# A change to a kernel

A Trainium2 kernel in raw Bass. Each change is traced through the code before it is run; then its result is given, and at the end why.

## The inputs

From the reference program:

~~~python
D_MODEL = 1024
BATCH = 1
SEQ = 1024
DEPTH = 2
QBLOCK = 128
WINDOW = 128
EPS = 1e-6
ROPE_THETA = 10000.0
MLA_HEADS = D_MODEL // 128
MLA_Q_RANK = D_MODEL // 4
MLA_KV_RANK = D_MODEL // 8
MLA_NOPE = 64
MLA_ROPE = 32
MLA_V = 64
SWA_HEADS = D_MODEL // 128
SWA_KV_HEADS = SWA_HEADS // 4
SWA_HEAD_DIM = 64
FOX_HEADS = D_MODEL // 64
FOX_HEAD_DIM = 64
FOX_WIDTH = FOX_HEADS * FOX_HEAD_DIM
FORGET_BIAS_INIT = 2.0
EVEN_WIDTH = MLA_HEADS * MLA_V + SWA_HEADS * SWA_HEAD_DIM
EVEN_SPLITS = (MLA_Q_RANK, MLA_KV_RANK, MLA_ROPE, SWA_HEADS * SWA_HEAD_DIM,
               SWA_KV_HEADS * SWA_HEAD_DIM, SWA_KV_HEADS * SWA_HEAD_DIM, EVEN_WIDTH)
ODD_SPLITS = (FOX_WIDTH, FOX_WIDTH, FOX_WIDTH, FOX_HEADS, FOX_WIDTH)
N_EVEN = (DEPTH + 1) // 2
N_ODD = DEPTH // 2
DEPTH_2 = 1
MIX_WIDTH = D_MODEL
MLSTM_WIDTH = D_MODEL // 2
MLSTM_HEADS = 4
MLSTM_HEAD_DIM = MLSTM_WIDTH // MLSTM_HEADS
CHUNK = 64
CONV_WIDTH = 4
POOL_WIDTH = MIX_WIDTH - MLSTM_WIDTH
MEM_LEN = 256
def setup_inputs(seed=0):
    out = dict(first_inputs(seed))
    for name, value in second_inputs(seed + 1).items():
        if name != "x":
            out[name + "_2"] = value
    return out
def setup_inputs(seed=0):
    import zlib
    import numpy as np
    out = dict(_drawn_inputs(seed))
    spreads = {}
    factors = {'e_g_in': 3.056,
     'e_g_q_a': 8.0,
     'e_g_kv_a': 8.0,
     'e_sinks': 36.514,
     'b_i_2': 64.0,
     'head_norm_g_2': 4.912,
     'router_bias_2': 2.912,
     'ln_moe_b_2': 2.853,
     'o_g_in': 8.0,
     'o_b_f': 5.364,
     'pool_scale_2': 3.677}
    for name, (base, spread) in spreads.items():
        noise = np.random.default_rng([zlib.crc32(name.encode()), seed]).standard_normal(out[name].shape)
        drawn = base * np.exp(spread * noise) if base else spread * noise
        out[name] = __import__('jax').numpy.asarray(drawn.astype(out[name].dtype))
    for name, factor in factors.items():
        out[name] = (out[name] * factor).astype(out[name].dtype)
    return out
~~~

## The kernel

This version passes the check below. Parts that the changes do not touch are left out, as marked.

~~~python
from contextlib import ExitStack
import concourse.bass as bass
from concourse import mybir
F32 = mybir.dt.float32
BF16 = mybir.dt.bfloat16
I32 = mybir.dt.int32
U32 = mybir.dt.uint32
ALU = mybir.AluOpType
ACT = mybir.ActivationFunctionType
AXX = mybir.AxisListType.X
MUL, ADD, SUB, MAX, MIN = ALU.mult, ALU.add, ALU.subtract, ALU.max, ALU.min
S = 1024
# ... lines 13 to 18 left out
BIG = 1e30
# ... lines 20 to 25 left out
MSC = 96.0 ** -0.5
SCALE_M = 128.0 ** -0.5
C_ID = 0
C_MQ = 128
# ... lines 30 to 37 left out
C_N = 904
# ... lines 39 to 42 left out
KW = 256
class Event:
    def __init__(self, sem, base=0):
        self.sem, self.base, self.n = sem, base, 0
# ... lines 47 to 60 left out
    def wait_ge(self, event, value):
        if value > self.seen.get(id(event), 0):
            self.eng.wait_ge(event.sem, event.base + value)
            self.seen[id(event)] = value
class Chain:
    def __init__(self, eng, sem):
        self.eng, self.sem, self.n = eng, sem, 0
# ... lines 68 to 70 left out
    def done(self):
        self.eng.wait_ge(self.sem, self.n)
def program(nc, x, positions, e_g_in, e_w_in, e_g_q_a, e_w_q_up, e_g_kv_a, e_w_kv_up, e_sinks, e_w_out,
# ... lines 74 to 78 left out
    with ctx:
        def event(name):
            return Event(ctx.enter_context(nc.semaphore(name)))
        vec, act, pe, pool, sync = nc.vector, nc.scalar, nc.tensor, nc.gpsimd, nc.sync
        A = ctx.enter_context(nc.sbuf_tensor("arena", [128, 52920], F32))
        PS = ctx.enter_context(nc.psum_tensor("banks", [128, 4096], F32))
        identb = ctx.enter_context(nc.sbuf_tensor("identb", [128, 128], BF16))
        maskq = ctx.enter_context(nc.sbuf_tensor("maskq", [128, 128], BF16))
# ... lines 87 to 107 left out
        XB = [area(4 * KW) for _ in range(3)]
        SCR = area(60 * KW)
        CST = area(C_N)
        ST = area(528)
        WF = area(8 * 36).rearrange("p (k c) -> p k c", k=8)
        ident = CST[:, C_ID:C_ID + 128]
        def scr(kb, words):
            return SCR[:, int(kb * KW):int(kb * KW) + words]
        def bank(b, n=1):
            return PS[:, 512 * b:512 * (b + n)]
        def cols(buf, t):
            return buf[:, :, 128 * t:128 * t + 128]
        def tiled(buf, k):
            return buf.rearrange("p (k c) -> p k c", k=k)
        st_at = [0]
        def stats(n):
            a = st_at[0]
            st_at[0] += n
            assert st_at[0] <= 528
            return ST[:, a:a + n]
        def mm(o, a, b, start, stop):
            return pe.matmul(o, a, b, start=start, stop=stop)
        def tr(o, a):
            return pe.transpose(o, a, ident)
        d_w = [event(f"weights_{i}_landed") for i in range(4)]
        w_at = {}
        def weights(name, slot, parts):
            d_w[slot].n += 16 * parts
            w_at[name] = (d_w[slot], d_w[slot].n)
            return WR[slot]
        def landed(eng, name):
            eng.wait_ge(*w_at[name])
        wA = tiled(weights("latents", 0, 1)[:, 0:8 * 416], 8)
        w1 = weights("up", 1, 3)
        wqk, wkv = tiled(w1[:, 0:1536], 2), w1[:, 1536:2560]
        w_g1 = tiled(weights("gates of mla", 2, 1), 8)
        VM = tiled(WR[3], 8)
        w_sq = tiled(weights("queries of swa", 0, 1), 8)
        w_skv = tiled(weights("keys of swa", 1, 1)[:, 0:2048], 8)
        w_g2 = tiled(weights("gates of swa", 2, 1), 8)
        w_o1 = [tiled(weights("out 1a", 3, 1), 8), tiled(weights("out 1b", 0, 1), 8)]
        fw = [tiled(weights(f"fox {p}", (1, 3)[p % 2], 4), 8) for p in range(8)]
        w_o2 = [tiled(weights("out 2a", 3, 1), 8), tiled(weights("out 2b", 1, 1), 8)]
        turns = (0, 2, 3, 1)
        mw = [tiled(weights(f"mix {h}", turns[h], 4), 8) for h in range(4)]
        w_pin = tiled(weights("pools", 0, 1), 8)
        w_pmix = tiled(weights("pool mix", 2, 1)[:, 0:512], 4)
        w_o3 = [tiled(weights("out 3a", 3, 1), 8), tiled(weights("out 3b", 1, 1), 8)]
        wx = [tiled(weights(f"memory {j}", turns[j], 1), 8) for j in range(4)]
        wq = [tiled(weights(f"cross {j}", turns[j], 1), 8) for j in range(2)]
        w_o4 = [tiled(weights("out 4a", 3, 1), 8), tiled(weights("out 4b", 1, 1), 8)]
        wgu = [tiled(weights(f"expert {e}", turns[e % 4], 2), 8) for e in range(16)]
        c_v = event("vector_step")
        c_a = event("scalar_step")
        V = Waits(vec)
        C = Waits(act)
        P = Waits(pe)
        G = Waits(pool)
        Y = Waits(sync)
        vs = Chain(vec, c_v.sem)
        cs = Chain(act, c_a.sem)
        sq_done, eps_done, pow_done = event("squares_summed"), event("variance"), event("root")
        xn_done, x_turned = event("tile_normed"), event("tile_turned")
        ht_a, ht_v = event("turned_out_by_act"), event("turned_out_by_dve")
        proj_done, res_done = event("projected"), event("added")
        d_x = [event(f"x_landed_{i}") for i in range(3)]
        d_sx = [event(f"x_stored_{i}") for i in range(3)]
        d_sn = [event(f"normed_stored_{i}") for i in range(2)]
        d_c = event("constants_landed")
        d_pos = event("positions_landed")
        d_g = event("gains_landed")
        const_done = event("constants_cast")
# ... lines 180 to 198 left out
        cosT = tiled(w1[:, 2560:2816], 8)
        sinT = tiled(w1[:, 2816:3072], 8)
        CQT, CKVT, KPT = OT[:, 6:8, :], w1[:, 3072:4096], OT[0:32, 4, :]
# ... lines 202 to 216 left out
        def sp_entry():
            wi = e_w_in[0]
            load(XB[0], x[0][0:128, :], d_x[0])
            load(GN, row(e_g_in[0]), d_ge)
            load(CST, cst[:, 0:C_N], d_c)
            load(XB[1], x[0][128:256, :], d_x[1])
            load_k(wA, wi[:, 0:416], d_w[0])
            load(posi[:, :], positions[0].rearrange("(t p) -> p t", p=128), d_pos)
            load(XB[2], x[0][256:384, :], d_x[2])
# ... lines 226 to 229 left out
            for t in range(3, NT):
                Y.wait_ge(xn_done, t - 2)
                load(XB[t % 3], x[0][128 * t:128 * t + 128, :], d_x[t % 3])
# ... lines 233 to 241 left out
        def dve_constants():
            V.wait_ge(d_c, 16)
            vec.tensor_copy(identb[:, :], ident).then_inc(const_done.sem, 1)
            vec.tensor_copy(maskq[:, :], CST[:, C_MQ:C_MQ + 128]).then_inc(const_done.sem, 1)
        def dve_angles_1():
# ... lines 247 to 250 left out
            for t in range(NT):
                vs(vec.tensor_scalar(ang3[:, t, :], CST[:, C_IF:C_IF + 16], posf[:, t:t + 1], None, MUL))
            vs.done()
            vs(vec.tensor_scalar(kk, ang, 1.0 / TWO_PI, MAGIC, MUL, ADD))
        def dve_angles_2():
# ... lines 256 to 261 left out
            vs(vec.tensor_scalar(sa, ang, -3.1415925, 3.1415925, MAX, MIN))
# ... lines 263 to 268 left out
            vec.tensor_scalar(kk, kk, -3.1415925, 3.1415925, MAX, MIN).then_inc(angles_done.sem, 1)
# ... lines 270 to 322 left out
        def act_entry_squares(t):
            C.wait_ge(d_x[t % 3], 16 * (t // 3 + 1))
            C.wait_ge(x_turned, 2 * t - 2)
            act.activation(XN[t % 2], XB[t % 3], ACT.Square, scale=1.0 / 32.0,
                           accum_out=ent[t % 3][:, 0:1]).then_inc(sq_done.sem, 1)
        def act_entry():
            act_entry_squares(0)
            act_entry_squares(1)
            for i in range(NT + 2):
                if i >= 2:
# ... lines 333 to 336 left out
                    act.activation(cn[:, 0:256], lb[:, 0:256], ACT.Square, scale=1.0 / 16.0, accum_out=s[:, 0:1])
                    act.activation(cn[:, 256:384], lb[:, 256:384], ACT.Square, scale=128.0 ** -0.5,
                                   accum_out=s[:, 1:2]).then_inc(lat_sq.sem, 1)
                if i < NT:
                    C.wait_ge(x_turned, 2 * i + 1)
                    act.activation(HT[:, 0:4, 128 * i:128 * i + 128], tiled(bank(4), 4), ACT.Copy).then_inc(ht_a.sem, 1)
# ... lines 343 to 349 left out
        def dve_entry_norm(t):
            V.wait_ge(pow_done, t + 1)
            vec.scalar_tensor_tensor(XN[t % 2], XB[t % 3], ent[t % 3][:, 2:3], GN, MUL, MUL).then_inc(xn_done.sem, 1)
# ... lines 353 to 406 left out
        QT8 = tiled(scr(0, 8192), 8)
        KA = [scr(32 + 4 * i, 1024) for i in range(4)]
# ... lines 409 to 417 left out
        def pe_queries():
            meet(P, entry_over)
            landed(P, "up")
            for i in range(NT + 1):
                if i < NT:
                    P.wait_ge(v_out, i - 1)
                    sb, gb = bank(2 * (i % 2), 2), bank(6 + i % 2)
                    for n in range(2):
                        for k in range(2):
                            mm(sb[:, 512 * n:512 * n + 384], CQT[:, k, 128 * i:128 * i + 128],
                               wqk[:, k, 384 * n:384 * n + 384], k == 0, k == 1)
                    mm(gb, CKVT[:, 128 * i:128 * i + 128], wkv[:, 512:1024], True, True).then_inc(q_proj.sem, 1)
                if i == NT:
                    P.wait_ge(v_out, NT)
                    for j in range(4):
                        pe_mla_first(j)
                if i >= 1:
                    t = i - 1
                    P.wait_ge(q_roped, t + 1)
                    P.wait_ge(qt_a, t)
                    P.wait_ge(qt_v, t)
                    for half in range(2):
                        tb = bank(4 + half)
                        for j in range(4):
                            h = 4 * half + j
                            m = tr(tb[0:96, 128 * j:128 * j + 128], QTOK[t % 2][:, 96 * h:96 * h + 96])
                        m.then_inc(q_turned.sem, 1)
        def act_queries():
            meet(C, entry_over)
            for i in range(NT + 1):
                if i < NT:
                    C.wait_ge(q_proj, i + 1)
# ... lines 450 to 456 stand in the diff
                    C.wait_ge(q_turned, 2 * t + 1)
                    act.activation(QT8[0:96, 0:4, 128 * t:128 * t + 128], tiled(bank(4)[0:96, :], 4),
                                   ACT.Copy).then_inc(qt_a.sem, 1)
        def dve_queries():
            meet(V, entry_over)
            for i in range(NT + 1):
                if i < NT:
                    V.wait_ge(v_out, i + 1)
                    q3 = tiled(QTOK[i % 2][:, 0:768], 8)[:, :, 64:96]
                    tmp = tiled(QTOK[i % 2][:, 768:1024], 8)
                    co = cosT[:, i:i + 1, :].to_broadcast([128, 8, 32])
                    s0 = sinT[:, i:i + 1, 0:16].to_broadcast([128, 8, 16])
                    s1 = sinT[:, i:i + 1, 16:32].to_broadcast([128, 8, 16])
                    vs(vec.tensor_tensor(tmp[:, :, 0:16], q3[:, :, 16:32], s0, MUL))
                    vs(vec.tensor_tensor(tmp[:, :, 16:32], q3[:, :, 0:16], s1, MUL))
                    vs.done()
                    vs(vec.tensor_tensor(q3, q3, co, MUL))
                    vs.done()
                    vec.tensor_tensor(q3, q3, tmp, ADD).then_inc(q_roped.sem, 1)
                if 1 <= i <= 4:
                    vec.tensor_copy(KA[i - 1][64:96, :], KPT).then_inc(kpe_done.sem, 1)
                if i >= 1:
                    t = i - 1
                    V.wait_ge(q_turned, 2 * t + 2)
                    vec.tensor_copy(QT8[0:96, 4:8, 128 * t:128 * t + 128],
                                    tiled(bank(5)[0:96, :], 4)).then_inc(qt_v.sem, 1)
        at8 = [stats(8) for _ in range(6)]
        s_done, mx_done, ex_done = event("scores"), event("row_max"), event("exponentials")
        p_turned, pt_a, pt_v = event("weights_turned"), event("turned_weights_by_act"), event("turned_weights_by_dve")
        pv_done, gr_done, og_done = event("weighted_values"), event("gates_by_sums"), event("gated")
        f_pe, f_a, gate_done = event("filler_projected"), event("filler_out"), event("gate_ready")
        class Pairs:
            def __init__(self, pairs, units, gates, weights, turned_weights, gates_by_sums, gates_turned):
                self.n = 8 * pairs
                self.weights, self.PT = weights, turned_weights
                self.GR, self.GRT = gates_by_sums, gates_turned
                self.s, self.mx, self.ex = s_done.block(2 * self.n), mx_done.block(2 * self.n), ex_done.block(2 * self.n)
# ... lines 494 to 521 left out
            def turned(self, eng, key):
                eng.wait_ge(p_turned, self.t + self.turn[key] + 1)
        def pe_turn(st, i, h):
            t = i % 8
            P.wait_ge(ex_done, st.ex + 2 * i + h + 1)
            for c in range(1 + t // 4):
                tb = st.bank_free(("p", i, h, c))
                for j in range(min(4, t + 1 - 4 * c)):
                    b = 4 * c + j
                    m = tr(tb[:, 128 * j:128 * j + 128], st.weights(i, h)[:, 128 * b:128 * b + 128])
                m.then_inc(p_turned.sem, 1)
        def turned_out(st, eng, i, h):
            t, m = i % 8, i % 4
            for c in range(1 + t // 4):
                key = ("p", i, h, c)
                if st.by_act(key) == (eng is C):
                    w = min(4, t + 1 - 4 * c)
                    st.turned(eng, key)
# ... lines 540 to 570 left out
        def act_pairs(st, exponentials, filler):
            for s in range(st.n + 1):
                if s < st.n:
                    exponentials(s)
                if s >= 1:
                    for dst, src in turned_out(st, C, s - 1, 0):
                        act.activation(dst, src, ACT.Copy).then_inc(pt_a.sem, 1)
                filler(s)
                if s >= 1:
                    for dst, src in turned_out(st, C, s - 1, 1):
                        act.activation(dst, src, ACT.Copy).then_inc(pt_a.sem, 1)
                    if s % 4 == 0 and st.by_act(("o", s // 4 - 1)):
                        st.turned(C, ("o", s // 4 - 1))
                        C.wait_ge(og_done, st.og + s // 4 - 1)
                        act.activation(st.GRT, bank(5), ACT.Copy).then_inc(pt_a.sem, 1)
        def dve_pairs(st, largest, gate, gate_ready, filler):
            for s in range(st.n + 2):
                if s < st.n:
                    largest(s)
                if 1 <= s <= st.n:
                    i = s - 1
                    p, t, a8 = i // 8, i % 8, at8[i % 6]
                    V.wait_ge(ex_done, st.ex + 2 * i + 2)
                    vs(vec.reciprocal(a8[:, 4:6], a8[:, 2:4]))
                    V.wait_ge(gate_done, gate_ready(p, t))
                    if i >= 4:
                        st.turned(V, ("o", i // 4 - 1))
                    vs.done()
                    vec.tensor_tensor(tiled(st.GR[:, i % 4, :], 2), tiled(gate(p, t), 2),
                                      a8[:, 4:6].rearrange("p (h c) -> p h c", c=1).to_broadcast([128, 2, 64]),
                                      MUL).then_inc(gr_done.sem, 1)
                if s >= 2 and (s - 2) % 4 == 3:
                    g = (s - 2) // 4
                    V.wait_ge(pv_done, st.pv + g + 1)
                    st.emptied(V, ("o", g))
                    vec.tensor_tensor(OT[:, g // 2, 512 * (g % 2):512 * (g % 2) + 512], bank(6), st.GRT, MUL).then_inc(og_done.sem, 1)
                if 1 <= s <= st.n:
                    for h in range(2):
                        for dst, src in turned_out(st, V, s - 1, h):
                            vec.tensor_copy(dst, src).then_inc(pt_v.sem, 1)
                    if s % 4 == 0 and not st.by_act(("o", s // 4 - 1)):
                        st.turned(V, ("o", s // 4 - 1))
                        V.wait_ge(og_done, st.og + s // 4 - 1)
                        vec.tensor_copy(st.GRT, bank(4)).then_inc(pt_v.sem, 1)
                filler(s)
        OG = [stats(128) for _ in range(2)]
        GE = [XB[2][:, 0:256], XB[2][:, 256:512]]
        def act_gate(src, u, free):
            C.wait_ge(gate_done, free)
            act.activation(GE[u % 2][:, 0:128], src, ACT.Tanh, scale=0.5).then_inc(f_a.sem, 1)
        def dve_gate(dst, src, u, f):
            V.wait_ge(f_a, f)
# ... lines 623 to 628 stand in the diff
        MLA_BANKS = (6, 7, 0, 1)
        MLA_UNITS = [("g", 0), ("g", 1), ("k", 0), ("g", 2), ("k", 1)] + [("g", t) for t in range(3, 8)]
        MLA_STEPS = ((0,), (1,), (2, 3), (4, 5), (6,), (7,), (8,), (9,))
        def mla_bank(q, u):
            if q == 0:
                return bank(MLA_BANKS[u % 4])
            return bank(6 if MLA_UNITS[u][0] == "k" else 7)
        def mla_gates(u):
            return len([x for x in MLA_UNITS[:max(u, 0)] if x[0] == "g"])
        def pe_mla_unit(q, u):
            kind, n = MLA_UNITS[u]
            if kind == "k":
                m = mm(mla_bank(q, u), wkv[:, 128 * q:128 * q + 128], CKVT[:, 512 * n:512 * n + 512], True, True)
            else:
                landed(P, "gates of mla")
                for k in range(NK):
                    m = mm(mla_bank(q, u)[:, 0:128], HT[:, k, 128 * n:128 * n + 128], w_g1[:, k, 128 * q:128 * q + 128],
                           k == 0, k == 7)
            m.then_inc(f_pe.sem, 1)
        def pe_mla_first(u):
            P.wait_ge(f_a, mla.fa + u - 3)
            P.wait_ge(gate_done, mla.g + mla_gates(u - 3))
            pe_mla_unit(0, u)
        def pe_mla_filler(s):
            q = s // 8 + 1
            if q > 3:
                return
            for u in MLA_STEPS[s % 8]:
                if MLA_UNITS[u][0] == "k":
                    P.wait_ge(f_a, mla.fa + 10 * q + u)
                    P.wait_ge(og_done, mla.og + 2 * (q - 1))
                else:
                    P.wait_ge(f_a, mla.fa + 10 * q + (u - 1 if u in (3, 5) else u))
                    P.wait_ge(gate_done, mla.g + 8 * q + mla_gates(u))
                pe_mla_unit(q, u)
        def act_mla_unit(q, u):
            C.wait_ge(f_pe, mla.f + 10 * q + u + 1)
            zb = mla_bank(q, u)
            kind, n = MLA_UNITS[u]
            if kind == "k":
                C.wait_ge(s_done, mla.s + 16 * (q - 1))
                for h in range(2):
                    m = act.activation(KA[2 * (q % 2) + h][0:64, 512 * n:512 * n + 512], zb[64 * h:64 * h + 64, :], ACT.Copy)
                m.then_inc(f_a.sem, 1)
            else:
                act_gate(zb[:, 0:128], 8 * q + n, mla.g + 8 * q + n - 1)
        def act_mla_filler(s):
            if s < 24:
                for u in MLA_STEPS[s % 8]:
                    act_mla_unit(s // 8 + 1, u)
        def dve_mla_unit(q, u):
            kind, n = MLA_UNITS[u]
            if kind == "g":
                dve_gate(GT[q % 2][:, n, :], mla_bank(q, u)[:, 0:128], 8 * q + n, mla.fa + 10 * q + u + 1)
        def dve_mla_filler(s):
            if s < 24:
                for u in MLA_STEPS[s % 8]:
                    dve_mla_unit(s // 8 + 1, u)
        def pe_mla_scores(s):
            p, t = s // 8, s % 8
# ... lines 689 to 701 stand in the diff
            meet(P, queries_over)
            P.wait_ge(f_a, mla.fa + 9)
            P.wait_ge(gate_done, mla.g + 7)
            pe_pairs(mla, pe_mla_scores, lambda p, h, b: VM[:, b, 64 * (2 * p + h):64 * (2 * p + h) + 64], pe_mla_filler)
        def act_mla_exponentials(s):
# ... lines 707 to 716 stand in the diff
            for u in range(10):
                act_mla_unit(0, u)
            act_pairs(mla, act_mla_exponentials, act_mla_filler)
        def dve_mla_largest(s):
# ... lines 721 to 729 stand in the diff
        KS = [scr(0, 1024), scr(4, 1024)]
        VS = tiled(scr(8, 1024), 8)
        QS = [scr(12, 1024), scr(16, 1024)]
        SW = [scr(20 + 2 * i, 512) for i in range(4)]
        PW = [scr(28 + 2 * i, 512) for i in range(8)]
        GRS = [tiled(scr(44, 512), 4), tiled(XB[2][:, 512:1024], 4)]
        GRTS = scr(46, 512)
        DM = CST[:, C_DM:C_DM + 256]
        sw_added, sw_max, sw_exp = event("window_masked"), event("window_max"), event("window_exponentials")
        sw_turned, sw_out, sw_pv, sw_gated = event("window_turned"), event("window_turned_out"), event("window_values"), event("window_gated")
        ws_done, sw_gr = event("window_scores"), event("window_gates_by_sums")
        for e in (sw_added, sw_max, sw_exp, ws_done, sw_gr):
            e.block(32)
        for e in (sw_pv, sw_gated):
            e.block(8)
        sw_turned.block(40)
        sw_out.block(40)
        swa_f, swa_fa, swa_g = f_pe.block(50), f_a.block(50), gate_done.block(32)
        swa_over = over(sw_gated, sw_out, f_a, gate_done, sw_turned, sw_pv)
        SWA_FIRST = [("k", 0, 0), ("k", 0, 1)] + [("v", 0, t) for t in range(8)] + [("q", 0, 0), ("q", 0, 1)]
        SWA_STEPS = [[("g", s // 8, s % 8)] + ([("q", s // 8 + 1, s % 8 // 5)] if s < 24 and s % 8 in (2, 5) else []) for s in range(32)]
        SWA_UNITS = SWA_FIRST + [u for step in SWA_STEPS for u in step]
        def swa_gates(n):
            return len([u for u in SWA_UNITS[:max(n, 0)] if u[0] == "g"])
        def swa_queries(p):
            return SWA_UNITS.index(("q", p, 1)) + 1
        def swa_bank(unit):
            return (7, 2, 3)[SWA_UNITS.index(unit) % 3]
        def pe_swa_unit(unit, b, free):
# ... lines 759 to 761 left out
            if kind == "k":
                for k in range(NK):
                    m = mm(bank(b), w_skv[:, k, 0:128], HT[:, k, 512 * j:512 * j + 512], k == 0, k == 7)
            elif kind == "v":
                for k in range(NK):
                    m = mm(bank(b)[:, 0:128], HT[:, k, 128 * j:128 * j + 128], w_skv[:, k, 128:256], k == 0, k == 7)
            elif kind == "q":
                landed(P, "queries of swa")
                for k in range(NK):
                    m = mm(bank(b), w_sq[:, k, 128 * q:128 * q + 128], HT[:, k, 512 * j:512 * j + 512], k == 0, k == 7)
            else:
                landed(P, "gates of swa")
# ... lines 774 to 776 left out
        def act_swa_unit(unit, b):
            kind, q, j = unit
            C.wait_ge(f_pe, swa_f + SWA_UNITS.index(unit) + 1)
            if kind == "k":
                for g in range(2):
                    for h in range(2):
                        m = act.activation(KS[g][64 * h:64 * h + 64, 512 * j:512 * j + 512],
                                           bank(b)[64 * g:64 * g + 64, :], ACT.Copy)
                m.then_inc(f_a.sem, 1)
            elif kind == "v":
                act.activation(VS[:, j, :], bank(b)[:, 0:128], ACT.Copy, scale=0.5).then_inc(f_a.sem, 1)
            elif kind == "q":
                C.wait_ge(ws_done, 8 * (q - 1))
                act.activation(QS[q % 2][:, 512 * j:512 * j + 512], bank(b), ACT.Copy, scale=0.125).then_inc(f_a.sem, 1)
# ... lines 791 to 805 left out
        def pe_swa():
            meet(P, mla_over)
            landed(P, "keys of swa")
            for n, unit in enumerate(SWA_FIRST):
                pe_swa_unit(unit, 6 + n % 2, n - 1)
            for s in range(32 + 3):
                if s < 32:
# ... lines 813 to 815 left out
                    sc = bank(0, 2)
                    P.wait_ge(sw_added, s)
                    P.wait_ge(f_a, swa_fa + swa_queries(p))
                    for h in range(2):
                        m = mm(sc[:, 512 * h + lo:512 * h + 256], QS[p % 2][64 * h:64 * h + 64, 128 * t:128 * t + 128],
# ... lines 821 to 858 left out
        def act_swa():
# ... lines 860 to 862 left out
            for s in range(32 + 3):
                if s < 32:
                    lo = 128 if s % 8 == 0 else 0
                    sw3, a8 = tiled(SW[s % 4], 2), at8[s % 6]
                    C.wait_ge(sw_max, s + 1)
                    for h in range(2):
                        act.activation(sw3[:, h, lo:256], sw3[:, h, lo:256], ACT.Exp, bias=a8[:, h:h + 1],
                                       accum_out=a8[:, 4 + h:5 + h])
                    act.activation(a8[:, 2:4], a8[:, 2:4], ACT.Exp).then_inc(sw_exp.sem, 1)
                for unit in swa_steps(s)[:1]:
                    act_swa_unit(unit, swa_bank(unit))
                if 1 <= s <= 32:
# ... lines 875 to 879 left out
                    act.activation(tiled(PW[i % 8], 2)[:, :, lo:256], tiled(bank(4 + k % 2), 2)[:, :, lo:256],
                                   ACT.Copy).then_inc(sw_out.sem, 1)
                for unit in swa_steps(s)[1:]:
                    act_swa_unit(unit, swa_bank(unit))
                if s >= 6 and s % 4 == 2:
# ... lines 885 to 888 left out
                    act.activation(GRTS, bank(4 + k % 2), ACT.Copy).then_inc(sw_out.sem, 1)
        def dve_swa():
            meet(V, mla_over)
            for s in range(32 + 4):
                if s < 32:
                    p, t = s // 8, s % 8
                    lo = 128 if t == 0 else 0
                    sc, sw3, a8 = bank(0, 2), tiled(SW[s % 4], 2), at8[s % 6]
# ... lines 897 to 899 left out
                    for h in range(2):
                        m = vec.scalar_tensor_tensor(sw3[:, h, lo:256], DM[:, lo:256], -2.0 ** -(2 * p + h + 1),
                                                     sc[:, 512 * h + lo:512 * h + 256], MUL, ADD)
                    m.then_inc(sw_added.sem, 1)
                    V.wait_ge(sw_added, s + 1)
                    vs(vec.tensor_reduce(a8[:, 0:2], sw3[:, :, lo:256], AXX, MAX))
                    vs.done()
                    vs(vec.tensor_tensor(a8[:, 0:2], a8[:, 0:2], snk[:, 2 * p:2 * p + 2], MAX))
                    vs.done()
                    vs(vec.tensor_tensor(a8[:, 2:4], snk[:, 2 * p:2 * p + 2], a8[:, 0:2], SUB))
                    vec.tensor_scalar(a8[:, 0:2], a8[:, 0:2], -1.0, None, MUL).then_inc(sw_max.sem, 1)
                if 1 <= s <= 32:
                    a8 = at8[(s - 1) % 6]
                    V.wait_ge(sw_exp, s)
                    vs(vec.tensor_tensor(a8[:, 4:6], a8[:, 4:6], a8[:, 2:4], ADD))
                    vs.done()
                    vs(vec.reciprocal(a8[:, 6:8], a8[:, 4:6]))
                if 2 <= s <= 33:
                    i = s - 2
                    p, t, a8 = i // 8, i % 8, at8[i % 6]
# ... lines 920 to 923 left out
                    vec.tensor_tensor(tiled(GRS[i // 4 % 2][:, i % 4, :], 2), tiled(GT[p % 2][:, t, :], 2),
                                      a8[:, 6:8].rearrange("p (h c) -> p h c", c=1).to_broadcast([128, 2, 64]),
# ... lines 926 to 934 left out
        def sp_window():
            wi = e_w_in[0]
            Y.wait_ge(f_pe, swa_f)
            load_k(w_skv, wi[:, 928:1184], d_w[1])
            load_k(w_g2, wi[:, 1696:2208], d_w[2])
            Y.wait_ge(pv_done, mla.pv + 8)
# ... lines 941 to 950 left out
        def load_tile(src, t, st):
            d = d_x[t % 3]
            load(XB[t % 3], src[128 * t:128 * t + 128, :], d)
# ... lines 954 to 958 left out
        def pe_out(st, w, names, before, more=None, ahead=None):
# ... lines 960 to 962 left out
            for i in range(NT + 2):
                if i < NT:
                    sb = bank(2 * (i % 2), 2)
                    P.wait_ge(res_done, st.res + i - 1)
                    for n in range(2):
                        for k in range(NK):
                            m = mm(sb[:, 512 * n:512 * n + 512], OT[:, k, 128 * i:128 * i + 128], w[n][:, k, :], k == 0, k == 7)
# ... lines 970 to 981 left out
        def act_turned(st, t):
            C.wait_ge(x_turned, st.turn + 2 * t + 1)
            act.activation(HT[:, 0:4, 128 * t:128 * t + 128], tiled(bank(4), 4), ACT.Copy).then_inc(ht_a.sem, 1)
# ... lines 985 to 987 left out
        def act_out_rms(st, before, stored):
            meet(C, before)
            for i in range(NT + 1):
                if i < NT:
# ... lines 992 to 995 left out
                    act.activation(XN[i % 2], XB[i % 3], ACT.Square, scale=1.0 / 32.0,
# ... lines 997 to 999 left out
        def dve_out_rms(st, before, xb, gains):
            meet(V, before)
            for i in range(NT + 1):
                if i < NT:
                    s, buf = ent[i % 3], XB[i % 3]
# ... lines 1005 to 1026 left out
        def sp_out1():
# ... lines 1028 to 1031 left out
            for t in range(NT):
                Y.wait_ge(res_done, out1.res + t + 1)
                sync.dma_start(x1[128 * t:128 * t + 128, :], XB[t % 3]).then_inc(d_sx[t % 3].sem, 16)
# ... lines 1035 to 1046 left out
        PF = [scr(48, 1024), scr(52, 1024), XB[0], XB[1]]
        LC, NLC = XB[0], XB[1]
# ... lines 1049 to 1071 left out
        def sp_fox():
# ... lines 1073 to 1079 left out
            for p in range(8):
# ... lines 1081 to 1083 left out
                if 1 <= p < 7:
                    Y.wait_ge(mx_done, fox.mx + 16 * p)
# ... lines 1086 to 1115 left out
        def act_fox_unit(q, j):
# ... lines 1117 to 1119 left out
            if j < 4:
                w, n = j // 2, j % 2
                C.wait_ge(s_done, fox.s + 16 * (q - 1))
                act.activation((QF, KF)[w][q % 2][:, 512 * n:512 * n + 512], zb, ACT.Copy,
                               scale=(-0.125, 1.0)[w]).then_inc(f_a.sem, 1)
            else:
                t, z3 = 2 * (j - 4), tiled(zb, 2)
                C.wait_ge(pv_done, fox.pv + 2 * (q - 1))
                act.activation(VG[q % 2][:, t:t + 2, 0:128], z3[:, :, 0:128], ACT.Copy, scale=0.5)
                C.wait_ge(gate_done, fox.g + 4 * q + j - 5)
                act.activation(tiled(GE[j % 2], 2), z3[:, :, 128:256], ACT.Tanh, scale=0.5).then_inc(f_a.sem, 1)
# ... lines 1131 to 1137 left out
        def pe_fox_scores(s):
# ... lines 1139 to 1141 left out
            P.wait_ge(mx_done, fox.mx + 2 * s)
# ... lines 1143 to 1147 left out
            for h in range(2):
                mm(bank(2 * h, 2)[:, n - 128:n], identn[:, :], maskq[:, :], False, True).then_inc(s_done.sem, 1)
# ... lines 1150 to 1167 left out
        def act_fox_exponentials(s):
            n, a8 = 128 * (s % 8 + 1), at8[s % 6]
            for h in range(2):
                C.wait_ge(mx_done, fox.mx + 2 * s + h + 1)
                w = fox.weights(s, h)[:, 0:n]
                act.activation(w, w, ACT.Exp, bias=a8[:, h:h + 1], scale=-1.0, accum_out=a8[:, 2 + h:3 + h]).then_inc(ex_done.sem, 1)
        def act_fox():
            meet(C, out1_over)
            C.wait_ge(ff_biased, 3)
            cs(act.activation(NLC[0:16, :], NLC[0:16, :], ACT.Exp, scale=-1.0))
            cs.done()
            act.activation(NLC[0:16, :], NLC[0:16, :], ACT.Ln, bias=1.0).then_inc(ff_exp.sem, 1)
# ... lines 1180 to 1184 left out
        def dve_fox_largest(s):
            p, n, a8 = s // 8, 128 * (s % 8 + 1), at8[s % 6]
            V.wait_ge(d_aug[p % 2], 32 * (p // 2 + 1))
            for h in range(2):
                V.wait_ge(s_done, fox.s + 2 * s + h + 1)
                if s >= 2:
                    fox.turned(V, ("p", s - 2, h, (s - 2) % 8 // 4))
                vec.tensor_tensor_reduce(fox.weights(s, h)[:, 0:n], NB[p % 2][:, h, 0:n], bank(2 * h, 2)[:, 0:n], 1.0, BIG,
                                         ADD, MIN, a8[:, h:h + 1]).then_inc(mx_done.sem, 1)
        def dve_fox():
# ... lines 1195 to 1202 left out
            lf, e, zz = LC[0:16, :], NLC[0:16, :], XB[2][0:16, :]
            vec.scalar_tensor_tensor(e, lf, -1.0, lf, MUL, MAX).then_inc(ff_biased.sem, 1)
            vs(vec.memset(zz, 1.0))
            V.wait_ge(ff_exp, 1)
            vs(vec.scalar_tensor_tensor(lf, lf, 0.0, e, MIN, SUB))
            vs.done()
            vec.tensor_tensor_scan(lf, zz, lf, 0.0, MUL, ADD).then_inc(decay_done.sem, 1)
            vec.tensor_scalar(identn[:, :], identb[:, :], -1.0, None, MUL).then_inc(decay_done.sem, 1)
# ... lines 1211 to 1234 left out
        class Units:
            def __init__(self, order):
                self.order = order
                self.of = {}
                n = {"a": 0, "v": 0}
                for i, (key, eng) in enumerate(order):
                    self.of[key] = (i, eng, n[eng])
                    n[eng] += 1
                self.p, self.a, self.v = f_pe.block(len(order)), f_a.block(n["a"]), f_v.block(n["v"])
            def bank(self, key):
                return bank(6 + self.of[key][0] % 2)
            def free(self, key):
                i = self.of[key][0]
# ... lines 1248 to 1250 left out
            def emptied(self, eng, key):
                _, by, n = self.of[key]
# ... lines 1253 to 1256 left out
            def made(self, eng, key):
                eng.wait_ge(f_pe, self.p + self.of[key][0] + 1)
# ... lines 1259 to 1277 left out
        PSC = stats(4)
# ... lines 1279 to 1383 left out
        def act_mix_tanh(h, w):
            C.wait_ge(conv_done, 2 * h + w + 1)
            C.wait_ge(silu_done, 2 * h + w)
            act.activation(EX, CV[h % 2][w], ACT.Tanh, scale=0.5).then_inc(conv_exp.sem, 1)
        def act_mix_qk(h, w, n):
# ... lines 1389 to 1391 left out
            act.activation(zb[:, 3 + 512 * n:515 + 512 * n], mix.bank(("qk"[w], h, n)), ACT.Copy).then_inc(f_a.sem, 1)
        def act_mix_vo(h, t):
# ... lines 1394 to 1397 left out
            act.activation(VO[h % 2][:, t, 0:128], zb[:, 0:128], ACT.Copy)
            act.activation(VO[h % 2][:, t, 130:258], zb[:, 128:256], ACT.Tanh, scale=0.5).then_inc(f_a.sem, 1)
# ... lines 1400 to 1472 left out
        def act_mix_gates_1():
            meet(C, out2_over)
            C.wait_ge(gate_step, 1)
            cs(act.activation(EXg, EXg, ACT.Exp, scale=-1.0))
            cs.done()
            act.activation(EXg, EXg, ACT.Ln, bias=1.0).then_inc(gate_act.sem, 1)
        def act_mix_states():
            C.wait_ge(gate_step, 3)
            act.activation(SO[0:4, :], SO[0:4, :], ACT.Exp).then_inc(gate_act.sem, 1)
        def act_mix_gates_2():
            for half in range(2):
                C.wait_ge(gate_step, 6 + half)
                act.activation(GC[:, 4 * half:4 * half + 4, 32:128], tiled(bank(4 + half), 4)[:, :, 32:128],
                               ACT.Exp).then_inc(gate_act.sem, 1)
        def dve_mix_gates_1():
# ... lines 1488 to 1498 left out
            vec.scalar_tensor_tensor(EXg, LF, -1.0, LF, MUL, MAX).then_inc(gate_step.sem, 1)
# ... lines 1500 to 1505 left out
            vec.tensor_copy(tiled(SEL[0:4, :], 4), tiled(CST[0:4, C_BD:C_BD + 32], 4)[:, :, 0:1].to_broadcast([4, 4, 128]))
# ... lines 1507 to 1509 left out
            vs(vec.scalar_tensor_tensor(LF, LF, 0.0, EXg, MIN, SUB))
            vs.done()
            vs(vec.tensor_tensor_scan(m_row, LF, IG, 0.0, ADD, MAX))
# ... lines 1513 to 1533 left out
        def dve_mix_states():
            V.wait_ge(gate_act, 2)
            so_b = tiled(SO[0:4, :], 1).to_broadcast([4, 4, 8])
            vec.tensor_tensor(tiled(SO4[0:4, :], 4), so_b, tiled(CST[0:4, C_BD:C_BD + 32], 4), MUL).then_inc(gate_step.sem, 1)
# ... lines 1538 to 1593 left out
        def act_mixer():
# ... lines 1595 to 1610 left out
            for s in range(32 + 3):
                if s < 32:
                    h, t = s // 8, s % 8
                    C.wait_ge(em_mask, s + 1)
                    act.activation(EM[s % 4], EM[s % 4], ACT.Exp, bias=GC[:, t, h:h + 1]).then_inc(em_exp.sem, 1)
                if s >= 3:
# ... lines 1617 to 1619 left out
                    act.activation(OT[:, h, 128 * t:128 * t + 128], bank(4)[:, 0:128], ACT.Copy).then_inc(hn_out.sem, 1)
# ... lines 1621 to 1624 left out
        def dve_decay(i):
            h, t = i // 8, i % 8
            V.wait_ge(z_done, i - 3)
            vec.tensor_tensor(EM[i % 4], WBC[h % 2][:, 128 * t:128 * t + 128], CST[:, C_MT:C_MT + 128],
                              ADD).then_inc(em_mask.sem, 1)
        def dve_chunk(i):
# ... lines 1631 to 1644 left out
            vs(vec.scalar_tensor_tensor(s[:, 0:1], num[:, 128:129], -1.0, num[:, 128:129], MUL, MAX))
            vs.done()
            vs(vec.tensor_tensor(s[:, 0:1], s[:, 0:1], GC[:, t, 64 + h:65 + h], MAX))
# ... lines 1648 to 1722 left out
        def act_pools(s):
            for piece in POOLS.get(s, ()):
                if piece[0] == "u":
# ... lines 1726 to 1731 left out
                    act.activation(UP[1 - g % 2][:, 512 * n:512 * n + 512], mix.bank(piece), ACT.Copy).then_inc(f_a.sem, 1)
                else:
                    g = piece[1]
                    C.wait_ge(z_done, 24)
                    for n in range(2):
                        mix.made(C, ("pm", g, n))
                        act.activation(OT[:, 4 + g, 512 * n:512 * n + 512], mix.bank(("pm", g, n)), ACT.Identity,
                                       scale=PSC[:, g:g + 1]).then_inc(f_a.sem, 1)
        def dve_pools(s):
            for piece in POOLS.get(s - 1, ()):
                g = piece[1]
                if piece[0] == "u" and piece[2] == 1:
# ... lines 1744 to 1753 left out
                    vs(vec.tensor_tensor(cur[:, 0:16], cur[:, 0:16], CST[:, C_IC + 16 * g:C_IC + 16 * g + 16], MUL))
# ... lines 1755 to 1769 left out
        def dve_out_ln(st, before, xb, gains, stored, per=16):
            meet(V, before)
            for i in range(NT + 2):
                if i < NT:
                    s, buf = lnst[i % 3], XB[i % 3]
# ... lines 1775 to 1793 left out
        def act_out_ln(st, before, ahead=None):
# ... lines 1795 to 1835 left out
        OX = [scr(48, 1024), XB[0]]
# ... lines 1837 to 1882 left out
        def pe_cross():
# ... lines 1884 to 1905 left out
            for s in range(NT + 3):
                if s < NT:
                    P.wait_ge(xe_done, s - 1)
                    sc = bank(2 * (s % 2), 2)
                    for h in range(4):
                        for k in range(2):
                            m = mm(sc[:, 256 * h:256 * h + 256], OT[:, 2 * h + k, 128 * s:128 * s + 128], KX[:, 2 * h + k, :],
# ... lines 1913 to 1942 left out
        def act_cross_ahead():
            for t in range(2):
                for half in range(2):
                    C.wait_ge(mem_turned, 2 * t + half + 1)
                    act.activation(MT[:, 4 * half:4 * half + 4, 128 * t:128 * t + 128], tiled(bank(4 + half), 4),
                                   ACT.Copy).then_inc(mem_a.sem, 1)
        def act_cross():
            meet(C, out3_over)
            for j in range(2):
                for c in range(4):
                    xu.made(C, ("k", j, c))
                    act.activation(KX[:, 4 * j + c, :], xu.bank(("k", j, c))[:, 0:256], ACT.Copy).then_inc(f_a.sem, 1)
            for j in range(2):
                for c in range(4):
                    for n in range(2):
                        xu.made(C, ("q", j, c, n))
                        act.activation(OT[:, 4 * j + c, 512 * n:512 * n + 512], xu.bank(("q", j, c, n)), ACT.Copy,
                                       scale=1.0 / 16.0).then_inc(f_a.sem, 1)
            for s in range(NT + 3):
                if 1 <= s <= NT:
# ... lines 1963 to 1965 left out
                    act.activation(PXT[t % 2][:, 0:512], bank(4), ACT.Copy).then_inc(px_a.sem, 1)
                if s < NT:
                    C.wait_ge(xm_done, s + 1)
                    C.wait_ge(px_turned, 2 * s - 2)
                    sc, e = bank(2 * (s % 2), 2), ent8[s % 3]
                    for h in range(4):
                        m = act.activation(PX[s % 2][:, 256 * h:256 * h + 256], sc[:, 256 * h:256 * h + 256], ACT.Exp,
                                           bias=e[:, h:h + 1], accum_out=e[:, 4 + h:5 + h])
                    m.then_inc(xe_done.sem, 1)
                if s >= 3:
                    t = s - 3
                    C.wait_ge(ox_turned, 2 * t + 1)
                    act.activation(OT[:, 0:4, 128 * t:128 * t + 128], tiled(bank(4), 4), ACT.Copy).then_inc(ox_a.sem, 1)
        def dve_cross():
# ... lines 1980 to 1986 left out
            for s in range(NT + 3):
                if s < NT:
                    V.wait_ge(xs_done, s + 1)
                    vec.tensor_reduce(ent8[s % 3][:, 0:4], tiled(bank(2 * (s % 2), 2), 4), AXX, MAX,
                                      negate=True).then_inc(xm_done.sem, 1)
# ... lines 1992 to 2073 left out
        TOK, GSL = rt(8), rt(32)
# ... lines 2075 to 2080 left out
        def act_route():
            C.wait_ge(r_done, NT)
            act.activation(SCO, bank(6)[:, 0:128], ACT.Exp, scale=-1.0).then_inc(r_exp.sem, 1)
        def pe_route_slots():
            P.wait_ge(r_chosen, 1)
            mm(bank(7)[:, 0:128], CST[:, C_TR:C_TR + 128], CH, True, True)
# ... lines 2087 to 2097 left out
        def dve_route():
# ... lines 2099 to 2109 left out
            vs(vec.tensor_tensor(M1, sv[:, :, 0], sv[:, :, 1], MAX))
            vs(vec.tensor_tensor(N1, sv[:, :, 0], sv[:, :, 1], MIN))
            vs(vec.tensor_tensor(M2, sv[:, :, 2], sv[:, :, 3], MAX))
            vs(vec.tensor_tensor(N2, sv[:, :, 2], sv[:, :, 3], MIN))
            vs.done()
            vs(vec.tensor_tensor(TT, M1, M2, MIN))
            vs(vec.tensor_tensor(N1, N1, N2, MAX))
            vs(vec.tensor_tensor(M1, M1, M2, MAX))
            vs.done()
            vs(vec.tensor_tensor(TT, TT, N1, MAX))
# ... lines 2120 to 2122 left out
            vs(vec.tensor_reduce(GM, v3(TT, 4), AXX, MAX))
# ... lines 2124 to 2138 left out
            vs(vec.tensor_reduce(RK, BT.rearrange("p (g j) -> p g j", j=3), AXX, ADD))
# ... lines 2140 to 2151 left out
            vs(vec.tensor_copy(KIND, CST[:, C_TI:C_TI + 1].to_broadcast([128, 32])))
# ... lines 2153 to 2165 left out
            eb = tiled(CST[:, C_EB:C_EB + 16], 1).to_broadcast([128, 8, 16])
# ... lines 2167 to 2180 left out
            vs(vec.tensor_reduce(D12[:, 0:8], v3(FAR, 16), AXX, MIN))
            vs(vec.tensor_reduce(D12[:, 8:16], v3(TMP, 16), AXX, MAX))
# ... lines 2183 to 2193 left out
            vs(vec.tensor_scalar(TOK, CST[:, C_TI:C_TI + 8], -float(S), None, ADD))
# ... lines 2195 to 2199 left out
            vec.tensor_scalar(IDX[:, :], bank(6)[:, 0:32], float(S), float(S - 1), ADD, MIN).then_inc(r_index.sem, 1)
# ... lines 2201 to 2204 left out
            vs(vec.tensor_reduce(MXC, PRE[:, 128:144], AXX, MAX))
            vs.done()
            vec.tensor_scalar(FLG[:, :], MXC, float(LIMIT), None, ALU.is_gt).then_inc(flag_done.sem, 1)
            vs(vec.tensor_reduce(GM, v3(GWt, 16), AXX, ADD))
# ... lines 2209 to 2221 left out
            for i_ in range(2):
                vs(vec.tensor_reduce(G12[:, 8 * i_:8 * i_ + 8], v3((TMP, FAR)[i_], 16), AXX, ADD))
# ... lines 2224 to 2273 left out
        def sp_moe():
# ... lines 2275 to 2277 left out
            load(XB[0], row(ln_moe_g_2[0]), d_g)
            load(XB[1], row(ln_moe_b_2[0]), d_g)
# ... lines 2280 to 2353 left out
        def act_moe_turned(j):
            C.wait_ge(xg_turned, 2 * j + 1)
            moe_turned(C, lambda dst, src: act.activation(dst, src, ACT.Copy), j, 0, bank(4), xt_a)
# ... lines 2357 to 2362 left out
        def act_moe():
# ... lines 2364 to 2367 left out
            for x in range(17):
                if x < 16:
                    C.wait_ge(gu_half, x + 1)
                    C.wait_ge(ht_done, x - 1)
                    act.activation(GEX[x % 2], bank(0)[:, 0:2 * NS], ACT.Tanh, scale=0.5).then_inc(ge_exp.sem, 1)
                for j in moe_turns(x)[:1]:
                    act_moe_turned(j)
                for i in moe_downs(x):
# ... lines 2376 to 2379 left out
                    act.activation(YS[i % 3][:, 0:512], bank((2, 6)[i % 2]), ACT.Identity,
                                   scale=GSL[:, c:c + 1]).then_inc(ys_a.sem, 1)
# ... lines 2382 to 2460 left out
        def act_all():
            for i in range(128):
                C.wait_ge(fb_z, i + 1)
                C.wait_ge(fb_t, i - 1)
                act.activation(HS[i % 2][:, 256:512], bank(6 + i % 2)[:, 0:256], ACT.Exp, scale=-1.0).then_inc(fb_x.sem, 1)
                C.wait_ge(fb_t, i + 1)
                C.wait_ge(fb_y, i - 1)
                act.activation(HF[i % 2], bank(4 + i % 2)[:, 0:256], ACT.Copy).then_inc(fb_tc.sem, 1)
# ... lines 2469 to 2509 left out
        def act_last():
            for t in range(NT):
                s = lnst[t % 3]
                C.wait_ge(mean_scaled, t + 1)
                act.activation(OTf[t], OTf[t], ACT.Identity, scale=s[:, 15:16], bias=s[:, 16:17]).then_inc(last_norm.sem, 1)
        def dve_last_out(t):
            V.wait_ge(d_g, g_moe + 32)
            V.wait_ge(last_norm, t + 1)
            vec.tensor_tensor(OTf[t], OTf[t], XB[0], MUL).then_inc(last_gain.sem, 1)
            V.wait_ge(last_gain, t + 1)
            vec.tensor_tensor(OTf[t], OTf[t], XB[1], ADD).then_inc(xn_done.sem, 1)
# ... lines 2521 to 2619 left out
def constants():
# ... lines 2621 to 2625 left out
    c[:, C_MQ:C_MQ + 128] = np.where(q[None, :] > q[:, None], -BIG, 0.0)
    c[:, C_MT:C_MT + 128] = np.where(q[:, None] > q[None, :], -BIG, 0.0)
    k = np.arange(256)
    dist = 128 + q[:, None] - k[None, :]
    c[:, C_DM:C_DM + 256] = np.where((dist >= 0) & (dist < 128), dist, BIG)
# ... lines 2631 to 2657 left out
~~~

## The check

Each version is built for the chip and then run in the instruction-level simulator with its race detector on. The run must end, and the outputs must be finite and agree with the reference within bounds. A version can fail by a data race, a semaphore race, a deadlock, NaN or inf, wrong values, a read of memory that it has not written, or a refusal by the build. The simulator fills memory that was never written with NaN and refuses most reads of bytes that still belong to an earlier tile.

## Change 1, to the kernel above

~~~diff
--- before.py
+++ after.py
@@ -450,7 +450,7 @@
                     C.wait_ge(q_turned, 2 * i - 2)
                     sb, gb, qt = bank(2 * (i % 2), 2), bank(6 + i % 2), QTOK[i % 2]
                     for n in range(2):
-                        act.activation(qt[:, 384 * n:384 * n + 384], sb[:, 512 * n:512 * n + 384], ACT.Copy, scale=MSC)
+                        act.activation(qt[:, 384 * n:384 * n + 384], sb[:, 512 * n:512 * n + 384], ACT.Copy, scale=-MSC)
                     act.activation(VM[:, i, :], gb, ACT.Copy, scale=0.5).then_inc(v_out.sem, 1)
                 if i >= 1:
                     t = i - 1
@@ -623,6 +623,7 @@
             vec.scalar_tensor_tensor(dst, GE[u % 2][:, 0:128], 1.0, src, ADD, MUL).then_inc(gate_done.sem, 1)
         GT = [tiled(XB[0], 8), tiled(XB[1], 8)]
         PM = [scr(48, 1024), scr(52, 1024), scr(56, 1024)]
+        MLM = w1[:, 0:1024]
         mla = Pairs(4, 10, 8, lambda i, h: PM[(2 * i + h) % 3], [tiled(WR[0], 8), tiled(A[:, 12288:16384], 8)],
                     tiled(XB[2][:, 512:1024], 4), w1[:, 2560:3072])
         mla_over = over(og_done, pt_a, pt_v, f_a, gate_done, p_turned, pv_done)
@@ -689,13 +690,13 @@
             n = 128 * (t + 1)
             P.wait_ge(f_a, mla.fa + 10 * p + 5)
             for h in range(2):
-                P.wait_ge(ex_done, mla.ex + 2 * s - 1 + h)
+                P.wait_ge(mx_done, mla.mx + 2 * s - 1 + h)
                 sc = bank(2 * h, 2)
                 for b in range(0, n, 512):
                     w = min(512, n - b)
-                    mm(sc[:, b:b + w], QT8[0:96, 2 * p + h, 128 * t:128 * t + 128], KA[2 * (p % 2) + h][0:96, b:b + w], True,
-                       b + w != n)
-                mm(sc[:, n - 128:n], identb[:, :], maskq[:, :], False, True).then_inc(s_done.sem, 1)
+                    m = mm(sc[:, b:b + w], QT8[0:96, 2 * p + h, 128 * t:128 * t + 128], KA[2 * (p % 2) + h][0:96, b:b + w], True,
+                           True)
+                m.then_inc(s_done.sem, 1)
         def pe_mla():
             for u in range(4, 10):
                 pe_mla_first(u)
@@ -707,10 +708,8 @@
             n, a8 = 128 * (s % 8 + 1), at8[s % 6]
             for h in range(2):
                 C.wait_ge(mx_done, mla.mx + 2 * s + h + 1)
-                if 2 * s + h >= 3:
-                    i, h_ = divmod(2 * s + h - 3, 2)
-                    mla.turned(C, ("p", i, h_, i % 8 // 4))
-                act.activation(mla.weights(s, h)[:, 0:n], bank(2 * h, 2)[:, 0:n], ACT.Exp, bias=a8[:, h:h + 1],
+                w = mla.weights(s, h)[:, 0:n]
+                act.activation(w, w, ACT.Exp, bias=a8[:, h:h + 1], scale=-1.0,
                                accum_out=a8[:, 2 + h:3 + h]).then_inc(ex_done.sem, 1)
         def act_mla():
             meet(C, queries_over)
@@ -721,9 +720,16 @@
             n, a8 = 128 * (s % 8 + 1), at8[s % 6]
             for h in range(2):
                 V.wait_ge(s_done, mla.s + 2 * s + h + 1)
-                vec.tensor_reduce(a8[:, h:h + 1], bank(2 * h, 2)[:, 0:n], AXX, MAX, negate=True).then_inc(mx_done.sem, 1)
+                if 2 * s + h >= 3:
+                    i, h_ = divmod(2 * s + h - 3, 2)
+                    mla.turned(V, ("p", i, h_, i % 8 // 4))
+                vec.tensor_tensor_reduce(mla.weights(s, h)[:, 0:n], MLM[:, 1024 - n:1024], bank(2 * h, 2)[:, 0:n], 1.0, BIG,
+                                         ADD, MIN, a8[:, h:h + 1]).then_inc(mx_done.sem, 1)
         def dve_mla():
             meet(V, queries_over)
+            vec.memset(MLM[:, 0:896], 0.0)
+            vs(vec.tensor_scalar(MLM[:, 896:1024], CST[:, C_MQ:C_MQ + 128], -1.0, None, MUL))
+            vs.done()
             for u in range(10):
                 dve_mla_unit(0, u)
             dve_pairs(mla, dve_mla_largest, lambda p, t: GT[p % 2][:, t, :], lambda p, t: mla.g + 8 * p + t + 1, dve_mla_filler)
~~~

### Trace

1. The hunks in order.
- `act_queries`: the copy into `QTOK` now scales by `-MSC`.
- New name `MLM = w1[:, 0:1024]`, the first 1024 columns of weight slot 1.
- `pe_mla_scores`: waits on `mx_done` instead of `ex_done`. The mask matmul goes, `stop` is True, and `s_done` sits on the last score matmul.
- `act_mla_exponentials`: works in place on the PM buffer with `scale=-1.0`. The ring wait is removed.
- `dve_mla_largest`: the ring wait moves here. `tensor_tensor_reduce` writes PM from `MLM` and the score banks, with a minimum into `a8`.
- `dve_mla`: a memset and a `tensor_scalar` fill `MLM`.

2. Signs. `QTOK` holds -q/sqrt(96). The rotary step is linear, so the negated sign survives into `QT8`, and the bank holds -s. `C_MQ` is -1e30 where q > k in the constant's construction. `MLM[:, 896:1024]` is its negation, so it is +1e30 there and 0 elsewhere. The result is w = -s + mask, and its minimum is -(row maximum). The exponential is exp(-w + a8) = exp(s - max), and masked places give exp(-1e30) = 0. The arithmetic closes.

3. Mask slice. For t = 0, n = 128 and the slice is 896:1024, only the diagonal block. For t = 3, n = 512 and the slice is 512:1024, 384 zeros then the block. For t = 7, n = 1024 and the slice is 0:1024. The last 128 columns always meet the diagonal block, and shapes match.

4. Accumulation groups. With n = 1024, b = 0 and b = 512 each start a group in its own 2 KiB bank with one matmul. Each passes start True and stop True, so no later add depends on them. `m` always exists, since n >= 128. `s_done` still increments once per h. Matmuls complete in order, so the increment on the last one covers the earlier one.

5. Score banks freed. For s = 1, h = 0 the wait is `mx_done >= mla.mx + 1`, the reduction of (0,0), which read bank 0. For h = 1 it is +2, the reduction of (0,1). In the middle, s = 12 waits 23 and 24, which are (11,0) and (11,1). The exponential no longer reads the banks, so the vector instruction is the only reader and its completion is enough.

6. PM ring. Instruction number 2s+h writes PM[(2s+h) % 3], whose last user is 2s+h-3. The removed wait on the ACT queue protected exactly that, and it returns on the vector queue ahead of the new writer. For s = 2, h = 0, `divmod(1, 2)` gives (0,1), and chunk 0 is its last. For s = 31, h = 1, 63 - 3 = 60 gives (30,0), with t = 6 and chunk 1. ACT reaches the buffer only after `mx_done`, so it inherits the order.

7. Could the moved wait deadlock? At step s, h = 1 the vector queue needs (s-1,0) turned. That needs `ex_done` of (s-1,0), which ACT produces in its step s-1, and `s_done` for s-1, already given. Vector copies of step s-2's turned weights lie in step s-1, ahead of this wait. The body of `pe_pairs` and `bank_free` is left out, so the order of the "o" turn cannot be fully walked. ACT formerly stood at the same wait, before its own copies. No cycle shows in the printed lines.

8. Operand legality. The reduction has one SBUF tensor input (`MLM`) and one PSUM input (the banks). Only one tensor input comes from PSUM, which the Trainium skill's PSUM page allows. The output is in SBUF. The memset and the `tensor_scalar` are fp32 over the arena.

9. Who else uses the `MLM` bytes at the start? `wqk = w1[:, 0:1536]` is read by `pe_queries`. `dve_queries` waits `v_out` up to 8. ACT posts that after `q_proj` 8, which comes after the last `wqk` matmul. So the memset does not meet a live read. `cosT`, `sinT` (2560:3072), `wkv` (1536:2560) and `CKVT` (3072:4096) do not overlap columns 0:1024. `mla.GRT` at 2560:3072 is apart too.

10. Fill before read. The memset carries no increment, but the `tensor_scalar` after it on the same queue does, and `vs.done()` waits for that. The vector queue is strict FIFO, with the next operation held behind the pipe flush as the engine page describes. The first reader comes after `vs.done()` and ten `dve_mla_unit` calls.

11. Who writes the bytes before the last read? Slot 1 is next given out by `w_skv = tiled(weights("keys of swa", 1, 1)[:, 0:2048], 8)`, which covers columns 0:2048 of the same `WR[1]`. `MLM` is columns 0:1024 of `w1 = weights("up", 1, 3)`, also `WR[1]`. The load in `sp_window` is
`Y.wait_ge(f_pe, swa_f)`
`load_k(w_skv, wi[:, 928:1184], d_w[1])`.
What does that wait cover?

12. `swa_f = f_pe.block(50)` starts after the MLA units. `MLA_UNITS` has 10 entries for each of four q, 40 in all (`mla.f + 10 * q + u + 1`). `pe_mla_filler(s)` has q = s // 8 + 1 and returns for q > 3, so the 40th increment falls at s = 23 with unit 9. That guarded `wkv`, read by the "k" units; `wqk` was dead by then. It says nothing of the vector reads of `MLM`.

13. Run the end by hand. At s = 23 the PE posts f_pe = 40 (relative to MLA), and the sync queue issues the DMA. The vector queue still has `dve_mla_largest(24)` to `(31)`. Each reads `MLM[:, 1024-n:1024]`: s = 24 reads 896:1024, s = 31 reads 0:1024. Those 16 reads wait on `s_done` and `p_turned`, never on `d_w[1]`. Conversely the load waits for no `mx_done` of s >= 24. The next wait, `Y.wait_ge(pv_done, mla.pv + 8)`, stands after this load. Eight steps of scores, exponentials and turns follow step 23, so the DMA lands among them.

14. Could ordering come from elsewhere? `pe_swa` waits on `mla_over` and then "keys of swa", but that orders the PE reads of the load, not the load itself. The body of `load_k` is left out, yet its call shows only the source, destination and semaphore. The write of 0:2048 and the reads of 0:1024 stay unordered. Landed weights would also replace the mask and give wrong scores for the last pair of heads.

15. Weighing. The sign algebra, mask slices, ring wait and bank release hold. The fault is the lifetime of `MLM`: the key weights are loaded into its bytes once the 40 fillers are projected, while the vector reductions of the last pair still read them. The lack of order holds on every schedule, so the race detector should report it before values are compared. The forecast is a data race in SBUF between the `w_skv` DMA and `dve_mla_largest` for s = 24 to 31.

Verdict before the run: it fails with a data race (chance of passing: 4 in 100).

### Result

The version failed with a data race.

~~~text
RaceCondition: Single-core race (core 0)
WRITE(arena) without proper synchronization with prior op READ(arena) which is DVE instruction #383, but this WRITE is only synchronized with DVE instructions through #380. The current op is SDMA packets on HWDGE queue of SP (qSPDynamicHW) engines 0,1,2,3,4,5,6,7,8,9,10,11,12,13,14,15 (#19 on engine 0).
Prior Instruction I-11838 : DVE TENSOR_TENSOR_REDUCE_ADD_MIN wait:S[weights_turned]>=71 out=[dt.float32@arena_set+50176:[[52920, 128], [1, 1024]], dt.float32@arena_set+52191:[[52920, 128], [1, 1]]] in=[dt.float32@arena_set+20480:[[52920, 128], [1, 1024]], dt.float32@banks_set+1024:[[4096, 128], [1, 1024]], 1000000000000000000000000000000, 1] isa_opcode=174 verify=True op_name=TENSOR_TENSOR_REDUCE_ADD_MIN rd1_en=True subdim=0 shape=CustomDveShape.TTSS imm2=0.0 row=1 perf_max=0 stateful=False 
Current Instruction I-74 :  SP DMACopy wait:S[filler_projected]>=40 out=[dt.float32@arena_set+20480:[[52920, 128], [256, 8], [1, 256]]] in=[dt.float32@in_e_w_in_dram_set+928:[[2208, 128], [282624, 8], [1, 256]]] queue=qSPDynamicHW mode=Copy oob_is_err=True cce_op=AluOpType.bypass single_packet=False ant_dge_precooked=True  update:S[weights_1_landed]+=16
~~~

## Trying a fix

Steps 11 to 13 found it: I-74 waits only for `filler_projected` at 40 and fills `MLM` from 20480. The range begins earlier: `weights_turned` 71 (66 weight turns, likely 5 gate turns) marks read #383 as (23,1). The load needs all 64 MLA increments of `mx_done`.

~~~diff
--- before.py
+++ after.py
@@ -942,4 +942,5 @@
             wi = e_w_in[0]
             Y.wait_ge(f_pe, swa_f)
+            Y.wait_ge(mx_done, mla.mx + 64)
             load_k(w_skv, wi[:, 928:1184], d_w[1])
             load_k(w_g2, wi[:, 1696:2208], d_w[2])
~~~

`mla.n` is 32, so `mx_done` counts 64 reductions, each incremented by the instruction that reads `MLM`. The sync queue then issues the key weights after the last read; the old wait still covers the projections. The risk is a deadlock, but the held loads serve the window attention, and the next wait, for `pv_done` at `mla.pv + 8`, already needs every MLA step. A fault beyond step 23 could still appear, although the sign algebra and ring hold. Chance of passing: 90 in 100.

The patched version passed the check.

The run confirms the forecast: the wait for all 64 reductions cures the fault in the simulator without a deadlock; the patched version was not run on a chip. It also holds `load_k(w_g2, ...)`, in slot 2, behind the reductions, which that load does not need. Issuing the `w_g2` load before the new wait, and the `w_skv` load after it, would leave `w_g2` unheld, but no run tested it.

## Why change 1 failed

The rule that decides the case is that a wait orders only the work that its semaphore's increments prove finished. It is seen in the code and the message. The wait on `f_pe` proves 40 projections by the PE; it does not prove that the last vector reductions are done.

Before the change nothing on the vector queue read columns 0:2048 in this phase. `wqk` was dead, and the reads of `wkv` were among the counted projections.

A chip has the same gap: nothing holds the DMA back until the last reads are done, and key weights could replace the mask (not run).

The trace in hindsight. The forecast before the run was right. Steps 11 to 13 decided it, by asking who next writes slot 1 and what `f_pe` 40 covers.

Step 13, "The vector queue still has `dve_mla_largest(24)` to `(31)`", and step 15, "for s = 24 to 31", start too late. With (23,1) loose as well, at least 17 reads are exposed, not "those 16".

Step 2's "`C_MQ` is -1e30 where q > k" is the wrong way round: `q[None, :] > q[:, None]` masks the places where the column, the key, exceeds the row, the query. The sign algebra does not depend on it.

Step 12's "It says nothing of the vector reads of `MLM`" is too broad. Through the PE's own waits on `gate_done` and `mx_done`, the 40 does order the reads up to s = 22; only later ones can be loose.

Step 10's "held behind the pipe flush" is no ordering proof. The Trainium skill's VectorE page says that the flush is not a data-visibility fence, and the memset has no increment of its own. The patched version keeps those lines.

Step 7 rested on the left-out `pe_pairs` and `bank_free`. The patched version keeps the moved ring wait and ran to the end, which settles that doubt for the simulator.

To carry over. When new data is placed in a reused buffer, find the next write of those bytes and check that the waits before it cover the last read by the engine that now reads there. A wait that covered the buffer's former readers need not cover a new one on another queue.
